# A change to a kernel

A Trainium2 kernel in raw Bass. Each change is traced through the code before it is run; then its result is given, and at the end why.

## The inputs

From the reference program:

~~~python
D_MODEL = 1024
BATCH = 1
SEQ = 512
DEPTH = 1
CHUNK = 64
Q_BLOCK = 128
SB_HEADS = 8
SB_HD = 64
SB_DIM = SB_HEADS * SB_HD
ML_HEADS = 4
ML_HD = 128
ML_DIM = ML_HEADS * ML_HD
CONV_W = 4
MEM_LEN = 256
MEM_HEADS = 4
MEM_HD = 128
MEM_DIM = MEM_HEADS * MEM_HD
N_BRANCH = 3
N_KEYS = 128
N_EXPERTS = N_KEYS * N_KEYS
PEER_HEADS = 8
PEER_QDIM = 256
PEER_HALF = PEER_QDIM // 2
PEER_TOPK = 16
PEER_BLOCK = 128
EPS = 1e-6
IN_COLS = 3 * SB_DIM + 3 * ML_DIM + 2 * ML_HEADS + ML_DIM + MEM_DIM + N_BRANCH * D_MODEL
kernel_name = "hybrid_stickbreak_mlstm_memxattn_peer"
_drawn_inputs = setup_inputs
def setup_inputs(seed: int = 0) -> dict:
    key = jax.random.key(seed)
    ks = jax.random.split(key, 26)
    def nrm(k, shape, scale):
        return jax.random.normal(k, shape, jnp.float32) * scale
    L = DEPTH
    return {
        "x": nrm(ks[0], (BATCH, SEQ, D_MODEL), 1.0),
        "mem": nrm(ks[1], (BATCH, MEM_LEN, D_MODEL), 1.0),
        "g_mix": 1.0 + nrm(ks[2], (L, D_MODEL), 0.1),
        "w_in": nrm(ks[3], (L, D_MODEL, IN_COLS), D_MODEL ** -0.5),
        "b_igate": nrm(ks[4], (L, ML_HEADS), 0.1),
        "b_fgate": 3.0 + nrm(ks[5], (L, ML_HEADS), 0.5),
        "conv_w": nrm(ks[6], (L, CONV_W, 2 * ML_DIM), 0.5),
        "conv_b": nrm(ks[7], (L, 2 * ML_DIM), 0.02),
        "ml_norm_g": 1.0 + nrm(ks[8], (L, ML_HD), 0.1),
        "mem_norm_g": 1.0 + nrm(ks[9], (L, D_MODEL), 0.1),
        "w_mem_kv": nrm(ks[10], (L, D_MODEL, 2 * MEM_DIM), D_MODEL ** -0.5),
        "q_norm_g": 1.0 + nrm(ks[11], (L, MEM_HD), 0.1),
        "k_norm_g": 1.0 + nrm(ks[12], (L, MEM_HD), 0.1),
        "w_sb_o": nrm(ks[13], (L, SB_DIM, D_MODEL), SB_DIM ** -0.5),
        "w_ml_o": nrm(ks[14], (L, ML_DIM, D_MODEL), ML_DIM ** -0.5),
        "w_mem_o": nrm(ks[15], (L, MEM_DIM, D_MODEL), MEM_DIM ** -0.5),
        "b_gate": nrm(ks[16], (L, N_BRANCH * D_MODEL), 0.1),
        "w_out": nrm(ks[17], (L, D_MODEL, D_MODEL), D_MODEL ** -0.5),
        "g_ffn": 1.0 + nrm(ks[18], (L, D_MODEL), 0.1),
        "w_peer_q": nrm(ks[19], (L, D_MODEL, PEER_HEADS * PEER_QDIM), D_MODEL ** -0.5),
        "peer_k1": nrm(ks[20], (L, PEER_HEADS, N_KEYS, PEER_HALF), PEER_HALF ** -0.5),
        "peer_k2": nrm(ks[21], (L, PEER_HEADS, N_KEYS, PEER_HALF), PEER_HALF ** -0.5),
        "peer_u": nrm(ks[22], (L, N_EXPERTS, D_MODEL), D_MODEL ** -0.5),
        "peer_v": nrm(ks[23], (L, N_EXPERTS, D_MODEL), 0.5),
    }
def setup_inputs(seed=0):
    import zlib
    import numpy as np
    out = dict(_drawn_inputs(seed))
    spreads = {}
    factors = {'b_igate': 64.0, 'conv_b': 3.348, 'q_norm_g': 3.16, 'k_norm_g': 3.259}
    for name, (base, spread) in spreads.items():
        noise = np.random.default_rng([zlib.crc32(name.encode()), seed]).standard_normal(out[name].shape)
        drawn = base * np.exp(spread * noise) if base else spread * noise
        out[name] = __import__('jax').numpy.asarray(drawn.astype(out[name].dtype))
    for name, factor in factors.items():
        out[name] = (out[name] * factor).astype(out[name].dtype)
    return out
~~~

## The kernel

This version passes the check below. Parts that the changes do not touch are left out, as marked.

~~~python
from contextlib import ExitStack
import concourse.bass as bass
import numpy as np
from concourse import mybir
F32 = mybir.dt.float32
F32R = mybir.dt.float32r
BF16 = mybir.dt.bfloat16
U32 = mybir.dt.uint32
ALU = mybir.AluOpType
ACT = mybir.ActivationFunctionType
AX = mybir.AxisListType
P = 128
T = 512
TT = T // P
D = 1024
KD = D // P
MEM = 256
MT = MEM // P
SBH, SBD = 8, 64
MLH = 4
NH = 4
HD = 128
BANK = 512
CAUSAL_AT = [0, 512, 1024, 896]
# ... lines 25 to 30 left out
NEG = -3.0e38
GT = 8
PAIR = 2
# ... lines 34 to 39 stand in the diff
N_GATE = N_TOP + PER_BLOCK * (NBLK // 4)
PAIRS = SBH // 2
MASKED = -1.0e30
EARLY = (N_GATE + 8, N_GATE + 12, N_GATE + 16)
SPREAD = 128.0
KEEP = 1.0 - 1.0 / SPREAD
I_T, I_IF, I_N, I_KV, I_G, I_BR, I_OUT, I_PQ = 0, 16, 17, 33, 41, 65, 77, 85
ITEMS = 101
# ... lines 48 to 54 stand in the diff
    if n in KV_AT:
        n = I_KV + KV_AT.index(n)
    elif I_KV <= n < I_G + GATES_IN_KV:
        n = I_G + (n - I_KV - 2) // 3
    return n + 1 if n > I_IF else n
EXP_AFTER, TURN_AFTER = (10, 20, 31, 44), (20, 33, 45, 52)
C_MIX, C_MEM, C_FFN, C_BGATE, C_CONVW, C_CONVB, C_MLG, C_QG, C_KG, NCOLS = 0, 8, 16, 24, 48, 80, 88, 89, 90, 91
def at_least(eng, sem, value):
    if isinstance(value, int) and value <= 0:
        return
    eng.wait_ge(sem, value)
def build(nc, A, out, gates_dram, pre_dram, acts_dram):
    ctx = ExitStack()
    with ctx:
        def sb(name, cols, dt=F32, rows=P):
            return ctx.enter_context(nc.sbuf_tensor(name, [rows, cols], dt))
        def sem(name):
            return ctx.enter_context(nc.semaphore(name))
        ident = sb("ident", P)
# ... lines 74 to 76 left out
        eps_col = sb("eps_col", 1)
# ... lines 78 to 81 left out
        roots = sb("roots", 64)
# ... lines 83 to 87 left out
        def carve(name, at, size, dt=F32):
# ... lines 89 to 99 left out
        w_raw = carve("w_raw", 14336, 4096)
# ... lines 101 to 127 left out
        pre_stage = carve("pre_stage", 5120, 1024)
# ... lines 129 to 166 left out
        xr4 = parts(xT_r, KD, T)
# ... lines 168 to 173 left out
        raw3 = w_raw.rearrange("p (s c) -> p s c", c=D)
        wr4 = w_r.rearrange("p (s w c) -> p s w c", s=2, w=2)
# ... lines 176 to 200 left out
        r_abs, r_f, r_lf, r_b, r_a, r_max, r_m, r_zero = (row(n) for n in range(8))
# ... lines 202 to 236 left out
        ps = ctx.enter_context(nc.psum_tensor("ps", [P, 8 * BANK], F32))
        def bank(b, n=1):
# ... lines 239 to 244 stand in the diff
        squared, rooted, scaled = sem("squared"), sem("rooted"), sem("scaled")
        turned, xT_hi, xT_out, memT_hi, memT_out = (
            sem("turned"), sem("xT_hi"), sem("xT_out"), sem("memT_hi"), sem("memT_out"))
# ... lines 248 to 254 stand in the diff
        pre_stored = [sem(f"pre_stored{s}") for s in range(2)]
        pre_back = [sem(f"pre_back{s}") for s in range(4)]
        y_hi, y_lo, m_hi, m_lo = sem("y_hi"), sem("y_lo"), sem("m_hi"), sem("m_lo")
        if_ln = sem("if_ln")
        rows_made, thr_made, cols_turned, cols_out = sem("rows_made"), sem("thr_made"), sem("cols_turned"), sem("cols_out")
# ... lines 260 to 287 left out
        u_hi, u_done, gelu_done = sem("u_hi"), sem("u_done"), sem("gelu_done")
        u_lo, u_lo_dve = sem("u_lo"), sem("u_lo_dve")
# ... lines 290 to 296 stand in the diff
                eng.wait_ge(w_lo_dve, made_by_dve + 1)
            elif not isinstance(n, int) or n >= 0:
                eng.wait_ge(w_lo_ready, n + (1 - made_by_dve))
        def wait_low_u(eng, n):
            if isinstance(n, int) and n < N_TOP:
                at_least(eng, u_lo, n + 1)
            else:
                eng.wait_ge(u_lo_dve, n - (N_TOP - 1))
        block = ctx.enter_context(nc.Block())
        @block.gpsimd
        def _(pool):
            pool.memset(ident[:, :], 0.0).then_inc(const_set, 1)
            pool.memset(neg_tri[:, :], -1.0).then_inc(const_set, 1)
            pool.memset(neg_ones[:, :], -1.0).then_inc(const_set, 1)
            pool.memset(eps_col[:, :], EPS).then_inc(const_set, 1)
# ... lines 312 to 322 left out
            def keep_causal(buf, done):
# ... lines 324 to 327 left out
                ins.then_inc(done, 1)
            def low_ws(base, count):
# ... lines 330 to 336 stand in the diff
                    with pool.Fori(0, count // 4) as o:
# ... lines 338 to 344 stand in the diff
            for h in range(MLH):
                pool.wait_ge(e_ready, h + 1)
                keep_causal(ew[h], e_masked)
            low_ws(I_G + 18, I_PQ + 1 - I_G - 18)
            pool.wait_ge(h_normed, 2 * TT)
            low_ws(I_PQ + 1, ITEMS - I_PQ - 1)
            pool.wait_ge(w_lo_ready, ITEMS - len(DVE_LOW))
            pool.iota(iota3, pattern=[[1, NKEYS], [0, PAIR]], base=0, channel_multiplier=0,
                      allow_small_or_imprecise_dtypes=True).then_inc(const_made, 1)
            for n in range(N_TOP):
                pool.wait_ge(u_hi, n + 1)
                pool.tensor_tensor(u2[n % 4][:, 1, :], u_raw[n % 4], u2[n % 4][:, 0, :].bitcast(F32),
                                   ALU.subtract).then_inc(u_lo, 1)
        @block.sync
# ... lines 359 to 365 stand in the diff
            load_item(0, 0)
            sp.dma_start(cols[:, :], A["cols"]).then_inc(params_in, 16)
            sp.dma_start(bif[:, :], A["bif"]).then_inc(params_in, 16)
            for s in range(1, 4):
                load_item(s, s)
# ... lines 371 to 377 stand in the diff
                load_item(I_IF + s, s)
            with sp.Fori((I_IF + 4) // 4, (I_KV - 1) // 4) as i:
                for s in range(4):
                    load_item(i * 4 + s, s, 1)
            sp.wait_ge(rows_made, 1)
            sp.dma_start(acts_dram[0, 0:4, :], r_max).then_inc(max_out, 16)
            loaded = I_KV - 1
            for m in range(24):
                while loaded <= gate_at(m) + 4:
                    load_item(loaded, loaded % 4)
# ... lines 388 to 392 left out
                sp.wait_ge(pre_out, m + 1)
                sp.dma_start(pre_dram[m // 2, :, (m % 2) * T:(m % 2 + 1) * T],
                             pre_stage[:, (m % 2) * T:(m % 2 + 1) * T]).then_inc(pre_stored[m % 2], 16)
# ... lines 396 to 433 left out
            sp.wait_ge(item_done, I_OUT)
            for n in range(2):
                load_u(n, n)
            sp.wait_ge(hT_done, KD)
# ... lines 438 to 488 left out
            with sp.Fori(1, NCH // 2 - 1) as j:
# ... lines 490 to 500 left out
            sp.wait_ge(stored, 16 * (TT + 1))
        @block.tensor
# ... lines 503 to 511 stand in the diff
                        pe.wait_ge(landed, k + 1)
                    for ww, wa in PARTS:
                        ins = pe.matmul(bank(b), wr4[:, s, ww, k * P:(k + 1) * P], act[:, wa, k, :],
                                        start=k == 0 and ww + wa == 0, stop=k == KD - 1 and ww == 1)
                ins.then_inc(item_done, 1)
            def n_item(n, s, j, b0, act, tiles, landed=None):
                take_item(n)
                for k in range(2):
                    if landed is not None:
                        pe.wait_ge(landed, (2 * j + k) // 2 + 1)
                    for t in range(tiles):
                        for ww, wa in PARTS:
                            ins = pe.matmul(bank(b0 + t), act[:, wa, 2 * j + k, t * P:(t + 1) * P],
                                            wr4[:, s, ww, k * BANK:(k + 1) * BANK],
                                            start=j == 0 and k == 0 and ww + wa == 0,
                                            stop=j == 3 and k == 1 and ww == 1, skip_group_check=True)
# ... lines 528 to 533 stand in the diff
                    ins = turn(bank(k)[:, i * P:(i + 1) * P], xs3[:, i, k * P:(k + 1) * P])
                    if i == TT - 1:
                        ins.then_inc(turned, 1)
            for n in range(4):
                t_item(n, n % 2, n, xr4, landed=xT_out if n == 0 else None)
            pe.wait_ge(scaled, TT + MT)
            for k in range(KD):
                for i in range(MT):
                    ins = turn(bank(4 + k // 2)[:, (k % 2 * MT + i) * P:(k % 2 * MT + i + 1) * P],
                               mems3[:, i, k * P:(k + 1) * P])
                ins.then_inc(turned, 1)
            with pe.Fori(1, I_IF // 4) as i:
                for s in range(4):
# ... lines 547 to 553 stand in the diff
                elif b == 1:
                    pe.wait_ge(proj_out, I_IF)
                    pe.wait_ge(rows_made, 1)
                elif b >= 2:
                    pe.wait_ge(n_out, (b - 1) * TT)
                for j in range(4):
                    n = I_N + 4 * b + j
# ... lines 561 to 569 stand in the diff
                for j in range(4):
                    n = KV_AT[4 * b + j]
                    n_item(n, n % 2, j, (4, 2)[b], mr4, MT)
# ... lines 573 to 577 left out
            def turn_rows():
                pe.wait_ge(thr_made, 1)
                pe.wait_ge(y_out, PAIRS - 1)
                for i, r in enumerate((r_a, r_m)):
                    for t in range(TT):
                        at = (i * TT + t) * 4
                        ins = turn(bank(6)[:, at:at + 4], r[:, t * P:(t + 1) * P], 4)
                ins.then_inc(cols_turned, 1)
            def causal(s, kt, q0=None):
                q0 = kt if q0 is None else q0
                at = s * 3 * BANK + CAUSAL_AT[kt] + (q0 - kt) * P
# ... lines 589 to 605 left out
            def sb_suffix(h):
                for w, made in enumerate((keep_hi, keep_lo)):
                    pe.wait_ge(made, h + 1)
                    for kt in range(TT):
                        upto = TT if h < 2 else min(kt + 2, TT)
                        for k2 in range(kt, upto):
                            behind = rest_r if h >= 2 and kt else ones_r
# ... lines 613 to 646 left out
            def ml_values(h):
                pe.wait_ge(w_ready, h + 1)
                for t in range(TT):
                    at = (h % 2 * 3 + t // 2) * BANK + (t % 2) * (HD + 1)
# ... lines 651 to 662 left out
            pe.wait_ge(num_out, MLH)
# ... lines 664 to 674 left out
            def mem_scores(h):
                at_least(pe, mexp_ready, h - 1)
                for t in range(TT):
                    at = (h % 2) * 2 * BANK + t * MEM
# ... lines 679 to 711 left out
            def branch(b):
                pe.wait_ge(y_lo, b + 1)
                for i in range(4):
                    n, b0 = I_BR + i, 2 * i
                    take_item(b * 4 + n, len(DVE_LOW))
                    if isinstance(b, int) and b == 0:
                        pe.wait_ge(*((mlT_out, 2), (mlT_out, MLH), (mpT_out, NH), (my_out, NH))[i])
                    else:
                        pe.wait_ge(br_used, b * 8 + (2 * i - 6))
                    for e in range(2):
                        for k in range(4):
                            for ww, wa in PARTS:
                                at = (wa * 4 + k) * T
# ... lines 725 to 807 left out
            pe.wait_ge(x2_made, KD)
# ... lines 809 to 812 left out
            def gate_group(g, s):
                pe.wait_ge(oh_ready, g + 1)
                at_least(pe, gate_out, g if s % 4 == 0 else g - 2)
                for q in range(GT):
                    for w in range(2):
                        at = (2 + 2 * (s % 4 % 3)) * BANK + q * P
# ... lines 819 to 840 left out
            def landed(s):
# ... lines 842 to 860 left out
        def _(act):
            steps = [0]
            def link(ins):
                steps[0] += 1
                ins.then_inc(act_step, 1)
                act.wait_ge(act_step, steps[0])
# ... lines 867 to 872 left out
            for dst, src in ((tri_r, neg_tri[:, :]), (ones_r, neg_ones[:, :]), (ident_bf, ident[:, :]), (mask_bf, mask)):
                act.activation(dst, src, ACT.Copy).then_inc(sb_consts, 1)
            def root_x(i):
                act.activation(roots[:, i:i + 1], sums[:, i:i + 1], ACT.Sqrt, bias=eps_col[:, :],
                               scale=1.0 / D).then_inc(rooted, 1)
# ... lines 878 to 887 left out
            def mem_norm():
# ... lines 889 to 891 left out
                act.activation(roots[:, TT:S_Q], sums[:, TT:S_Q], ACT.Sqrt, bias=eps_col[:, :],
                               scale=1.0 / D).then_inc(rooted, 1)
            def high_w(n, q):
                act.wait_ge(w_in[q], (n // 4 + 1) * 16 if isinstance(n, int) else n * 4 + (16 - 4 * q))
# ... lines 896 to 902 stand in the diff
                act.activation(xr4[:, 0, k, :], bank(k), ACT.Copy,
                               scale=cols[:, C_MIX + k:C_MIX + k + 1]).then_inc(xT_hi, 1)
            for n in range(4):
                act.wait_ge(item_done, n + 1)
                act.activation(projT3[:, n, :], bank(n), ACT.Copy, scale=SBD ** -0.5).then_inc(proj_out, 1)
                high_w(n + 2, (n + 2) % 4)
                if n == 0:
                    mem_norm()
            def project(i, last=False):
                for s in range(4):
                    act.wait_ge(item_done, i * 4 + (s + 1))
                    act.activation(projT[:, bass.ds((i * 4 + s) * T, T)], bank(s), ACT.Copy).then_inc(proj_out, 1)
                    if last and s == 2:
                        act.wait_ge(if_in, 16)
                        act.wait_ge(w_in[I_IF % 4], (I_IF // 4 + 1) * 16)
                        link(act.activation(raw3[:, I_IF % 4, :].rearrange("p (k c) -> p k c", c=P)[:, :, 32:32 + MLH],
                                            wf_raw.rearrange("p (k c) -> p k c", c=MLH), ACT.Copy))
                    high_w(i * 4 + (s + 2), (s + 2) % 4)
            with act.Fori(1, I_IF // 4 - 1) as i:
                project(i)
# ... lines 923 to 937 stand in the diff
                        act.activation(projT3[:, 8 + g, :], conv_out[:, g % 2, :], ACT.Silu).then_inc(silu_done, 1)
            for n in range(I_KV + 2, gate_at(2) + 4):
                high_w(n, n % 4)
            act.wait_ge(qk_squared, 2)
            act.activation(roots[:, S_Q:S_ML], sums[:, S_Q:S_ML], ACT.Sqrt, bias=eps_col[:, :],
                           scale=1.0 / HD).then_inc(qk_rooted, 1)
            high_w(I_G + 4, (I_G + 4) % 4)
            high_w(I_G + 5, (I_G + 5) % 4)
            def region(s):
                return ps[:, s * 3 * BANK:s * 3 * BANK + CAUSAL]
            def ln_pair(p):
                act.wait_ge(z_ready, p + 1)
                for h in range(2):
                    step(act.activation(lk[h], region(h), ACT.Abs))
# ... lines 952 to 960 stand in the diff
            def hi_part(h):
                act.wait_ge(*((keep_ready, h + 1) if h < 2 else (keep_summed, h - 1)))
                act.activation(lkr[0][h % 2], lk[h % 2], ACT.Copy).then_inc(keep_hi, 1)
            def exp_part(h):
                act.wait_ge(suffix_done, h + 1)
                at_least(act, y_done, h // 2)
                act.activation(aw[h % 2], region(h % 2), ACT.Exp).then_inc(a_ready, 1)
# ... lines 968 to 973 stand in the diff
                hi_part(2 * p)
                hi_part(2 * p + 1)
                high_ws(n, n + 1)
# ... lines 977 to 982 stand in the diff
            high_ws(I_G + 18, I_G + 19)
            act.activation(ml_o, ml_o, ACT.Sigmoid).then_inc(sig_o, 1)
            high_ws(I_G + 20, I_G + 21)
            act.wait_ge(ml_squared, 1)
            act.activation(roots[:, S_ML:S_H], sums[:, S_ML:S_H], ACT.Sqrt, bias=eps_col[:, :],
                           scale=1.0 / HD).then_inc(ml_rooted, 1)
            high_ws(I_G + 22)
            act.wait_ge(qk_normed, 1)
            for h in range(NH):
                act.wait_ge(qkT_done, h + 1)
                act.activation(mem_qT3[:, h, :], bank(h), ACT.Copy, scale=qg_scaled[:, 0:1]).then_inc(qkT_out, 1)
            act.wait_ge(qkT_done, NH + 1)
            act.activation(mem_kT, bank(4, 2), ACT.Copy, scale=cols[:, C_KG:C_KG + 1]).then_inc(qkT_out, 1)
            act.wait_ge(y_out, PAIRS)
            act.activation(y_r[:, 0:2048], y_sbT, ACT.Copy).then_inc(y_hi, 1)
            high_ws(I_G + 23)
            def mem_exp(h):
                act.wait_ge(mmax_ready, h + 1)
                at_least(act, mpT_done, h - 1)
                for t in range(TT):
                    at = (h % 2) * 2 * BANK + t * MEM
# ... lines 1004 to 1010 left out
            for h in range(NH):
                act.wait_ge(mpT_done, h + 1)
                at_least(act, my_done, h - 1)
                act.activation(probsT[:, h % 2, :, :], bank(4, 2).rearrange("p (m t) -> p m t", t=T),
                               ACT.Copy).then_inc(mpT_out, 1)
# ... lines 1016 to 1019 left out
            for h in range(MLH):
                act.wait_ge(mlT_done, h + 1)
                act.activation(yT[1][:, h, :], bank(h), ACT.Copy, scale=cols[:, C_MLG:C_MLG + 1]).then_inc(mlT_out, 1)
            act.wait_ge(mlT_out, MLH)
            act.activation(y_r[:, 4096:6144], y_mlT, ACT.Copy).then_inc(y_hi, 1)
            act.wait_ge(my_out, NH)
            act.wait_ge(y_lo, 2)
            act.activation(y_r[:, 8192:10240], y_memT, ACT.Copy).then_inc(y_hi, 1)
# ... lines 1028 to 1030 left out
            def merged_hi(q):
                act.wait_ge(gated, 10 + 2 * q)
                act.activation(merged_r[:, q * D:(q + 1) * D], mergedT[:, q * D:(q + 1) * D], ACT.Copy).then_inc(m_hi, 1)
# ... lines 1034 to 1055 left out
            for t in range(TT):
                c_ = slice(S_H + t, S_H + t + 1)
                link(square_h(1, t))
                act.activation(roots[:, c_], sums[:, c_], ACT.Sqrt, bias=sums[:, S_H + 8 + t:S_H + 9 + t],
                               scale=1.0 / D).then_inc(h_rooted, 1)
            high_w(I_PQ + 1, (I_PQ + 1) % 4)
            for k in range(KD):
                act.wait_ge(hT_done, k + 1)
                g_ = cols[:, C_FFN + k:C_FFN + k + 1]
                act.activation(hr4[:, 0, k, :], bank(k), ACT.Copy, scale=g_).then_inc(hT_hi, 1)
            def score_copy(g, s):
                act.wait_ge(score_done, g + 1)
                at_least(act, score_used, g - 1)
                act.activation(sc3[:, s % 2, :], bank(4 + s % 2), ACT.Copy).then_inc(score_out, 1)
            def high_u(n, s):
                act.wait_ge(u_in[s], (n - s) * 4 + 16 if isinstance(n, int) else n * 4 + (16 - 4 * s))
                at_least(act, u_done, n - 3)
                act.activation(u2[s][:, 0, :], u_raw[s], ACT.Copy, scale=KEEP).then_inc(u_hi, 1)
            def queries(i, last=False):
                for s in range(4):
                    act.wait_ge(item_done, i * 4 + (I_PQ + s + 1))
                    at_least(act, score_done, i * 4 + (s - 3))
                    act.activation(qryT3[:, s, :], bank(s), ACT.Copy).then_inc(pq_out, 1)
# ... lines 1079 to 1093 left out
            act.wait_ge(item_done, ITEMS)
            high_u(1, 1)
            score_copy(15, 15)
            def gate_exp(t):
                act.wait_ge(cand_top, t + 1)
                act.activation(lists[t % 2].gate, lists[t % 2].gate, ACT.Exp).then_inc(cand_exp, 1)
# ... lines 1100 to 1106 left out
            def gate_copy(g, i):
                act.wait_ge(gate_done, g + 1)
                act.activation(stage4[:, i // 4 % 2, :, (i % 4) * GT:(i % 4 + 1) * GT],
                               bank(2 + 2 * (i % 4 % 3), 2).rearrange("p (q k) -> p k q", k=NKEYS),
                               ACT.Copy).then_inc(gate_out, 1)
# ... lines 1112 to 1129 left out
            def prepare(n, s):
                act.wait_ge(v_in[s], (n - s) * 4 + 16 if isinstance(n, int) else n * 4 + (16 - 4 * s))
                at_least(act, down_done, n - 3)
                act.activation(v2[s][:, 0, :], vr[:, s, :], ACT.Copy, scale=KEEP).then_inc(v_hi, 1)
                act.wait_ge(w_full, n + 1)
                act.activation(w2[:, s, 0, :], wf[:, s % 2, :], ACT.Copy, scale=1.0 / SPREAD).then_inc(w_hi, 1)
# ... lines 1136 to 1145 left out
            with act.Fori(1, NCH) as c:
# ... lines 1147 to 1149 left out
        def _(dve):
            steps = [0]
            def link(ins):
                steps[0] += 1
                ins.then_inc(dve_step, 1)
                dve.wait_ge(dve_step, steps[0])
            dve.wait_ge(const_made, 4)
            dve.tensor_tensor(rest_r, neg_ones[:, :], neg_tri[:, :], ALU.subtract).then_inc(rest_made, 1)
# ... lines 1158 to 1167 stand in the diff
                dve.wait_ge(xT_hi, k + 1)
                dve.scalar_tensor_tensor(out=xr4[:, 1, k, :], in0=bank(k), scalar=cols[:, C_MIX + k:C_MIX + k + 1],
                                         in1=xr4[:, 0, k, :].bitcast(F32), op0=ALU.mult,
                                         op1=ALU.subtract).then_inc(xT_out, 1)
            dve.wait_ge(rooted, TT + 1)
            link(dve.reciprocal(rstd[:, TT:S_Q], roots[:, TT:S_Q]))
# ... lines 1174 to 1176 left out
            for k in range(KD):
                g_ = cols[:, C_MEM + k:C_MEM + k + 1]
                dve.wait_ge(turned, KD + k // 2 * 2 + 2)
# ... lines 1180 to 1182 left out
                dve.scalar_tensor_tensor(out=mr4[:, 1, k, :], in0=src, scalar=g_,
                                         in1=mr4[:, 0, k, :].bitcast(F32), op0=ALU.mult,
                                         op1=ALU.subtract).then_inc(memT_out, 1)
            def conv(g):
                dve.wait_ge(proj_out, 8 + g + 1)
                at_least(dve, silu_done, g - 1)
                x_, y_ = projT3[:, 8 + g, :], conv_out[:, g % 2, :]
                w = [cols[:, C_CONVW + g * 4 + k:C_CONVW + g * 4 + k + 1] for k in range(4)]
                link(dve.tensor_scalar(y_, x_, w[3], cols[:, C_CONVB + g:C_CONVB + g + 1], ALU.mult, ALU.add))
                for k in range(3):
                    lag = 3 - k
                    ins = dve.scalar_tensor_tensor(out=y_[:, lag:T], in0=x_[:, 0:T - lag], scalar=w[k],
                                                   in1=y_[:, lag:T], op0=ALU.mult, op1=ALU.add)
# ... lines 1196 to 1201 stand in the diff
            link(dve.tensor_tensor(r_lf, r_f, r_abs, ALU.subtract))
# ... lines 1203 to 1214 stand in the diff
                conv(2 * b + 1)
                dve.wait_ge(item_done, I_N + 4 * b + 4)
                for t in range(TT):
# ... lines 1218 to 1223 left out
                    if b == 3 and t == 1:
                        low_w(I_KV + 1)
            low_w(I_KV + 2)
            dve.wait_ge(n_out, 4 * TT)
            link(dve.tensor_tensor(qk_squares[:, 0:2048], mem_q, mem_q, ALU.mult))
            dve.tensor_reduce(sums[:, S_Q:S_K], qk_squares[:, 0:2048].rearrange("p (g c) -> p g c", c=HD), AX.X,
                              ALU.add).then_inc(qk_squared, 1)
# ... lines 1231 to 1237 stand in the diff
                dst = mem_k3 if t < MT else mem_v3
                dve.tensor_copy(dst[:, t % MT, :], bank((4, 2)[t // MT] + t % MT)).then_inc(n_out, 1)
            take_gate(0)
            low_w(I_KV + 4)
            low_w(I_KV + 5)
# ... lines 1243 to 1246 left out
            dve.tensor_reduce(sums[:, S_K:S_ML], qk_squares[:, 2048:3072].rearrange("p (g c) -> p g c", c=HD), AX.X,
                              ALU.add).then_inc(qk_squared, 1)
            take_gate(1)
            low_w(I_KV + 7)
# ... lines 1251 to 1267 left out
            def keep(h):
                dve.wait_ge(ln_ready, h + 1)
                dve.scalar_tensor_tensor(out=lk[h % 2], in0=region(h % 2), scalar=0.0, in1=lk[h % 2],
                                         op0=ALU.max, op1=ALU.add).then_inc(keep_ready, 1)
# ... lines 1272 to 1274 left out
                for k in (2, 1):
                    at = CAUSAL_AT[k] + P
# ... lines 1277 to 1281 left out
            def low_part(h):
                dve.wait_ge(keep_hi, h + 1)
                dve.tensor_tensor(lkr[1][h % 2], lk[h % 2], lkr[0][h % 2].bitcast(F32), ALU.subtract).then_inc(keep_lo, 1)
# ... lines 1285 to 1322 left out
            def divide(h):
# ... lines 1324 to 1331 left out
                for t in range(TT):
                    at = (h % 2 * 3 + t // 2) * BANK + (t % 2) * (HD + 1)
# ... lines 1334 to 1343 left out
            dve.wait_ge(num_out, MLH)
            link(dve.tensor_tensor(squares, y_ml, y_ml, ALU.mult))
            dve.tensor_reduce(sums[:, S_ML:S_H], squares.rearrange("p (g c) -> p g c", c=HD), AX.X,
                              ALU.add).then_inc(ml_squared, 1)
# ... lines 1348 to 1369 left out
            dve.tensor_tensor(y_r[:, 2048:4096], y_sbT, y_r[:, 0:2048].bitcast(F32), ALU.subtract).then_inc(y_lo, 1)
# ... lines 1371 to 1382 left out
            for b in (1, 2):
                dve.wait_ge(y_hi, b + 1)
                dve.tensor_tensor(y_r[:, b * 4096 + 2048:(b + 1) * 4096], (y_sbT, y_mlT, y_memT)[b],
                                  y_r[:, b * 4096:b * 4096 + 2048].bitcast(F32), ALU.subtract).then_inc(y_lo, 1)
# ... lines 1387 to 1400 left out
            def merged_lo(q):
                dve.wait_ge(m_hi, q + 1)
                dve.tensor_tensor(merged_r[:, 4096 + q * D:4096 + (q + 1) * D], mergedT[:, q * D:(q + 1) * D],
                                  merged_r[:, q * D:(q + 1) * D].bitcast(F32), ALU.subtract).then_inc(m_lo, 1)
# ... lines 1405 to 1413 left out
            def add_x(b, t):
                c_ = slice(b * BANK, (b + 1) * BANK)
                dve.tensor_tensor(h3[:, t, c_], bank(4 * b + t), xa3[:, t, c_], ALU.add).then_inc(h_out, 1)
# ... lines 1417 to 1423 left out
            dve.wait_ge(item_done, I_OUT + 4)
# ... lines 1425 to 1427 left out
            dve.tensor_scalar(sums[:, S_H + 8:S_H + 12], sums[:, S_H + 4:S_H + 8], 1.0 / D, EPS, ALU.mult,
                              ALU.add).then_inc(h_biased, 1)
            for t in range(TT):
                if t < TT - 1:
                    dve.wait_ge(out_tile, t + 1)
                else:
                    dve.wait_ge(item_done, I_OUT + 8)
# ... lines 1435 to 1439 left out
            for k in range(KD):
                g_ = cols[:, C_FFN + k:C_FFN + k + 1]
                dve.wait_ge(hT_hi, k + 1)
                dve.scalar_tensor_tensor(out=hr4[:, 1, k, :], in0=bank(k), scalar=g_, in1=hr4[:, 0, k, :].bitcast(F32),
                                         op0=ALU.mult, op1=ALU.subtract).then_inc(hT_out, 1)
            for k in range(KD):
                dve.wait_ge(hT_out, k + 1)
                dve.scalar_tensor_tensor(out=x2[:, k, :], in0=hr4[:, 1, k, :].bitcast(F32), scalar=SPREAD,
                                         in1=hr4[:, 0, k, :].bitcast(F32), op0=ALU.mult,
                                         op1=ALU.add).then_inc(x2_made, 1)
            def top16(vals, idx, width, src, src2):
                n = len(vals)
                def at(x, g):
# ... lines 1453 to 1485 left out
            def winners(t):
                L = lists[t % 2]
                b_ = best_v.rearrange("p (h r) -> p h r", r=TOPK)
                dve.tensor_tensor(L.gate.rearrange("p (h r) -> p h r", r=TOPK), b_,
                                  b_[:, :, 0:1].broadcast_to([P, PH, TOPK]), ALU.subtract).then_inc(cand_top, 1)
# ... lines 1491 to 1513 left out
            def take_lists(t):
# ... lines 1515 to 1518 left out
                dve.tensor_tensor(e_bf[:, 3, c_], bank(2)[:, 2 * P:3 * P], e_bf[:, 2, c_],
                                  ALU.subtract).then_inc(list_out, 1)
# ... lines 1521 to 1534 left out
            def one_hots(g, i):
                s, t0 = i % 8, g * GT
                at_least(dve, gate_done, g - 7)
# ... lines 1538 to 1543 left out
                at_least(dve, oh_ready, g)
                dve.tensor_tensor(oh_spare, iota4, rows_of(1), ALU.is_equal).then_inc(e2_ready, 1)
                dve.wait_ge(e2_ready, g + 1)
                dve.tensor_tensor(oh_tiles[3 * s + 1], oh_spare, rows_of(2), ALU.mult)
                dve.tensor_tensor(oh_tiles[3 * s + 2], oh_spare, rows_of(3), ALU.mult).then_inc(oh_ready, 1)
            def low_u(n, s):
# ... lines 1550 to 1559 stand in the diff
                    n = j * PER_BLOCK + (N_TOP + 3 * b)
# ... lines 1561 to 1567 stand in the diff
            gate_blocks(NBLK // 4 - 1, 3)
            for n in range(N_GATE - 2, N_GATE + 1):
                low_u(n, n % 4)
            def prepare_four(c, par, first=0, last=CH):
                for s in range(first, last):
# ... lines 1573 to 1576 left out
                    at_least(dve, w_lo, n - 1)
# ... lines 1578 to 1581 left out
                    dve.tensor_tensor(v2[s][:, 1, :], vr[:, s, :], v2[s][:, 0, :].bitcast(F32),
                                      ALU.subtract).then_inc(v_lo, 1)
                    dve.wait_ge(w_hi, n + 1)
                    dve.scalar_tensor_tensor(out=w2[:, s, 1, :], in0=w2[:, s, 0, :].bitcast(F32),
                                             scalar=-KEEP * SPREAD, in1=wf[:, s % 2, :], op0=ALU.mult,
                                             op1=ALU.add).then_inc(w_lo, 1)
# ... lines 1588 to 1598 left out
            for q in range(TT - 1):
                dve.wait_ge(tile_done, q + 1)
                dve.scalar_tensor_tensor(out=h3[:, q, :], in0=bank(2 * q, 2), scalar=SPREAD, in1=h3[:, q, :],
                                         op0=ALU.mult, op1=ALU.add).then_inc(flushed, 1)
            for h in range(2):
                c_ = slice(h * BANK, (h + 1) * BANK)
                dve.wait_ge(tile_done, TT + h)
                dve.scalar_tensor_tensor(out=h3[:, TT - 1, c_], in0=bank(2 * TT - 2 + h), scalar=SPREAD,
                                         in1=h3[:, TT - 1, c_], op0=ALU.mult, op1=ALU.add).then_inc(flushed, 1)
# ... lines 1608 to 1657 left out
~~~

## The check

Each version is built for the chip and then run in the instruction-level simulator with its race detector on. The run must end, and the outputs must be finite and agree with the reference within bounds. A version can fail by a data race, a semaphore race, a deadlock, NaN or inf, wrong values, a read of memory that it has not written, or a refusal by the build. The simulator fills memory that was never written with NaN and refuses most reads of bytes that still belong to an earlier tile.

## Change 1, to the kernel above

~~~diff
--- before.py
+++ after.py
@@ -34,6 +34,7 @@
 BLK = 32
 NBLK = T // BLK
 CH = 4
+WARM_TURNS = 32
 NCH = NKEYS // CH
 RING, N_PRE = 0, NKEYS
 N_TOP, PER_BLOCK = 56, 12
@@ -48,7 +49,10 @@
 PARTS = ((0, 0), (0, 1), (1, 0))
 KV_AT = (33, 34, 36, 37, 39, 40, 42, 43)
 GATES_IN_KV = 4
-DVE_LOW = tuple(I_KV + d for d in (1, 2, 4, 5, 7, 8, 10, 11))
+GATE_ASIDE = 5
+def gate_bank(m):
+    return 6 if m == GATE_ASIDE else 7
+DVE_LOW = (0, I_IF + 1) + tuple(I_KV + d for d in (1, 2, 4, 5, 7, 8, 10, 11))
 def gate_at(m):
     return I_KV + 2 + 3 * m if m < GATES_IN_KV else I_G + m
 def weights_of(n):
@@ -239,6 +243,7 @@
             return ps[:, b * BANK:(b + n) * BANK]
         const_set, const_made = sem("const_set"), sem("const_made")
         max_out, max_in, if_in, f_row = sem("max_out"), sem("max_in"), sem("if_in"), sem("f_row")
+        if_low, f_sum = sem("if_low"), sem("f_sum")
         params_in, keys_in, xa_in = sem("params_in"), sem("keys_in"), sem("xa_in")
         x_in = [sem(f"x_in{i}") for i in range(TT)]
         mem_in = sem("mem_in")
@@ -248,7 +253,7 @@
         act_step, dve_step, pool_step = sem("act_step"), sem("dve_step"), sem("pool_step")
         w_in = [sem(f"w_in{s}") for s in range(4)]
         w_hi_ready, w_lo_ready, item_done = sem("w_hi_ready"), sem("w_lo_ready"), sem("item_done")
-        w_lo_dve = sem("w_lo_dve")
+        w_lo_dve, w_one_hi = sem("w_lo_dve"), sem("w_one_hi")
         h_half, h_biased = sem("h_half"), sem("h_biased")
         proj_out, n_out, pq_out, h_out, out_tile = sem("proj_out"), sem("n_out"), sem("pq_out"), sem("h_out"), sem("out_tile")
         pre_out, sig_done, br_used, gated = sem("pre_out"), sem("sig_done"), sem("br_used"), sem("gated")
@@ -290,7 +295,7 @@
         v_hi, v_lo, w_full, w_hi, w_lo = sem("v_hi"), sem("v_lo"), sem("w_full"), sem("w_hi"), sem("w_lo")
         down_done, tile_done, flushed, stored = sem("down_done"), sem("tile_done"), sem("flushed"), sem("stored")
         CONSTS = 6
-        def wait_low_w(eng, n, made_by_dve=0):
+        def wait_low_w(eng, n, made_by_dve=1):
             if isinstance(n, int):
                 made_by_dve = sum(d < n for d in DVE_LOW)
             if isinstance(n, int) and n in DVE_LOW:
@@ -330,7 +335,7 @@
                 def four(o, m):
                     for q in range(m):
                         n = base + q
-                        pool.wait_ge(w_hi_ready, o * 4 + (n + 1))
+                        pool.wait_ge(w_hi_ready, o * 4 + n)
                         pool.tensor_tensor(wr4[:, n % 2, 1, :], raw3[:, n % 4, :], wr4[:, n % 2, 0, :].bitcast(F32),
                                            ALU.subtract).then_inc(w_lo_ready, 1)
                 if count >= 4:
@@ -338,7 +343,20 @@
                         four(o, 4)
                 if count % 4:
                     four(count // 4, count % 4)
-            low_ws(0, I_KV + 1)
+            pool.wait_ge(w_in[1], 16)
+            pool.wait_ge(w_lo_dve, 1)
+            pool.tensor_copy(wr4[:, 1, 0, :], raw3[:, 1, :]).then_inc(w_one_hi, 1)
+            pool.wait_ge(w_one_hi, 1)
+            pool.tensor_tensor(wr4[:, 1, 1, :], raw3[:, 1, :], wr4[:, 1, 0, :].bitcast(F32),
+                               ALU.subtract).then_inc(w_lo_ready, 1)
+            low_ws(2, I_IF - 2)
+            pool.wait_ge(w_hi_ready, I_IF)
+            raw_k = raw3[:, I_IF % 4, :].rearrange("p (k c) -> p k c", c=P)
+            hi_k = wr4[:, I_IF % 2, 0, :].rearrange("p (k c) -> p k c", c=P)
+            for i, done in ((0, if_low), (32, w_lo_ready)):
+                pool.tensor_tensor(hi_k[:, :, 64 + i:64 + i + MLH], raw_k[:, :, i:i + MLH],
+                                   hi_k[:, :, i:i + MLH].bitcast(F32), ALU.subtract).then_inc(done, 1)
+            low_ws(I_IF + 2, I_KV - 1 - I_IF)
             for n in (I_KV + 3, I_KV + 6, I_KV + 9):
                 low_ws(n, 1)
             low_ws(I_KV + 12, I_G + 6 - I_KV)
@@ -359,7 +377,7 @@
         def _(sp):
             for i in range(TT):
                 sp.dma_start(xs3[:, i, :], A["x"][i * P:(i + 1) * P, :]).then_inc(x_in[i], 16)
-            def load_item(n, s, skip=0, made_by_dve=0):
+            def load_item(n, s, skip=0, made_by_dve=1):
                 wait_low_w(sp, n - 4, made_by_dve)
                 w = weights_of(n) if isinstance(n, int) else n + skip
                 sp.dma_start(raw3[:, s, :], A["w"][w]).then_inc(w_in[s], 16)
@@ -371,7 +389,9 @@
             sp.dma_start(mems3, A["mem"].rearrange("(t p) d -> p t d", p=P)).then_inc(mem_in, 16)
             sp.dma_start(wf_raw.rearrange("p (k c) -> p k c", c=MLH),
                          A["w"][I_IF + 1].rearrange("p (k c) -> p k c", c=P)[:, :, 0:MLH]).then_inc(if_in, 16)
-            with sp.Fori(1, I_IF // 4) as i:
+            for n in range(4, 8):
+                load_item(n, n % 4)
+            with sp.Fori(2, I_IF // 4) as i:
                 for s in range(4):
                     load_item(i * 4 + s, s)
             for s in range(4):
@@ -503,9 +523,9 @@
         def _(pe):
             def turn(dst, src, rows_=P):
                 return pe.transpose(dst, src, ident[0:rows_, 0:rows_])
-            def take_item(n, made_by_dve=0):
+            def take_item(n, made_by_dve=1):
                 wait_low_w(pe, n, made_by_dve)
-            def t_item(n, s, b, act, landed=None, made_by_dve=0):
+            def t_item(n, s, b, act, landed=None, made_by_dve=1):
                 take_item(n, made_by_dve)
                 for k in range(KD):
                     if landed is not None:
@@ -528,6 +548,8 @@
                 ins.then_inc(item_done, 1)
             pe.wait_ge(const_set, CONSTS)
             pe.wait_ge(const_made, 4)
+            for i in range(WARM_TURNS):
+                turn(bank(7)[:, 0:P], ident[:, :])
             for i in range(TT):
                 pe.wait_ge(scaled, i + 1)
                 for k in range(KD):
@@ -547,7 +569,13 @@
                     pe.wait_ge(proj_out, i * 4 + (s - 3))
                     t_item(i * 4 + s, s % 2, s, xr4)
             pe.wait_ge(proj_out, I_IF - 3)
-            t_item(I_IF, 0, 0, xr4)
+            take_item(I_IF)
+            pe.wait_ge(if_low, 1)
+            for k in range(KD):
+                for wa in range(2):
+                    ins = pe.matmul(bank(0), wr4[:, I_IF % 2, 0, k * P:(k + 1) * P], xr4[:, wa, k, :],
+                                    start=k == 0 and wa == 0, stop=k == KD - 1 and wa == 1)
+            ins.then_inc(item_done, 1)
             for b in range(4):
                 if b == 0:
                     pe.wait_ge(memT_out, KD)
@@ -561,9 +589,9 @@
                     n_item(n, n % 2, j, 4 * (1 - b % 2), xr4, TT)
             pe.wait_ge(n_out, 3 * TT)
             def gate_item(m):
-                at_least(pe, pre_out, m)
+                at_least(pe, pre_out, m - (m == GATE_ASIDE))
                 n = gate_at(m)
-                t_item(n, n % 2, 7, xr4)
+                t_item(n, n % 2, gate_bank(m), xr4)
             for b in range(2):
                 if b == 1:
                     pe.wait_ge(n_out, 4 * TT)
@@ -896,7 +924,6 @@
                 at_least(act, item_done, n - 1)
                 act.activation(wr4[:, q % 2, 0, :], raw3[:, q, :], ACT.Copy).then_inc(w_hi_ready, 1)
             high_w(0, 0)
-            high_w(1, 1)
             act.wait_ge(params_in, 32)
             for k in range(KD):
                 act.wait_ge(turned, k + 1)
@@ -923,15 +950,18 @@
             project(I_IF // 4 - 1, last=True)
             high_w(I_N + 1, (I_N + 1) % 4)
             act.wait_ge(item_done, I_N)
-            act.activation(r_zero, bank(0)[32:32 + MLH, :], ACT.Copy).then_inc(f_row, 1)
-            act.wait_ge(f_row, 1)
+            for dst, at in ((r_zero, 32), (r_f, 96), (r_max, 64)):
+                act.activation(dst, bank(0)[at:at + MLH, :], ACT.Copy).then_inc(f_row, 1)
+            act.wait_ge(f_sum, 1)
             link(act.activation(r_abs, r_zero, ACT.Abs, bias=bif[:, 1:2]))
             link(act.activation(r_abs, r_abs, ACT.Exp, scale=-1.0))
+            high_w(I_N + 2, (I_N + 2) % 4)
             act.activation(r_abs, r_abs, ACT.Ln, bias=1.0).then_inc(if_ln, 1)
             for b in range(4):
                 for j in range(4):
                     n = I_N + 4 * b + j + 2
-                    high_w(n, n % 4)
+                    if n > I_N + 2:
+                        high_w(n, n % 4)
                     if j >= 2:
                         g = 2 * b + j - 2
                         act.wait_ge(conv_done, g + 1)
@@ -952,9 +982,6 @@
                 for h in range(2):
                     act.wait_ge(act_step, steps[0] - 1)
                     step(act.activation(lk[h], lk[h], ACT.Exp, scale=-1.0))
-                if p == 0:
-                    act.wait_ge(rows_made, 1)
-                    act.activation(r_m, r_m, ACT.Exp, scale=-1.0).then_inc(thr_made, 1)
                 for h in range(2):
                     act.wait_ge(act_step, steps[0] - 1 + h)
                     act.activation(lk[h], lk[h], ACT.Ln, bias=1.0).then_inc(ln_ready, 1)
@@ -968,6 +995,7 @@
             def high_ws(*ns):
                 for n in ns:
                     high_w(n, n % 4)
+            act.activation(roots[:, 61:62], eps_col[:, :], ACT.Exp)
             for p in range(PAIRS):
                 ln_pair(p)
                 n = I_G + GATES_IN_KV + 3 * p + 2
@@ -977,6 +1005,9 @@
                 exp_part(2 * p)
                 exp_part(2 * p + 1)
                 high_ws(n + 2)
+                if p == 0:
+                    act.wait_ge(rows_made, 1)
+                    act.activation(r_m, r_m, ACT.Exp, scale=-1.0).then_inc(thr_made, 1)
             for h in range(MLH):
                 act.wait_ge(d_ready, h + 1)
                 act.activation(ew[h], ew[h], ACT.Exp, scale=-1.0).then_inc(e_ready, 1)
@@ -1158,10 +1189,15 @@
             dve.wait_ge(x_in[1], 16)
             dve.scalar_tensor_tensor(out=work[:, D:2 * D], in0=xs3[:, 1, :], scalar=1.0, in1=xs3[:, 1, :], op0=ALU.mult,
                                      op1=ALU.mult, accum_out=sums[:, 1:2]).then_inc(squared, 1)
+            def low_w(n):
+                dve.wait_ge(w_hi_ready, max(n, 1))
+                dve.tensor_tensor(wr4[:, n % 2, 1, :], raw3[:, n % 4, :], wr4[:, n % 2, 0, :].bitcast(F32),
+                                  ALU.subtract).then_inc(w_lo_dve, 1)
             for i in range(TT):
                 dve.wait_ge(rooted, i + 1)
                 link(dve.reciprocal(rstd[:, i:i + 1], roots[:, i:i + 1]))
                 dve.tensor_scalar(xs3[:, i, :], xs3[:, i, :], rstd[:, i:i + 1], None, ALU.mult).then_inc(scaled, 1)
+            low_w(0)
             dve.wait_ge(params_in, 32)
             dve.tensor_scalar(qg_scaled[:, :], cols[:, C_QG:C_QG + 1], HD_SCALE, None, ALU.mult).then_inc(q_scaled, 1)
             for k in range(KD):
@@ -1196,6 +1232,9 @@
                     if k < 2:
                         link(ins)
                 ins.then_inc(conv_done, 1)
+            low_w(I_IF + 1)
+            dve.wait_ge(f_row, 3)
+            dve.tensor_tensor(r_zero, r_zero, r_f, ALU.add).then_inc(f_sum, 1)
             dve.wait_ge(if_ln, 1)
             link(dve.tensor_scalar(r_f, r_zero, bif[:, 1:2], 0.0, ALU.add, ALU.min))
             dve.memset(r_zero, 0.0)
@@ -1203,12 +1242,9 @@
             link(dve.tensor_tensor_scan(r_b, r_lf, r_zero, 0.0, ALU.add, ALU.add))
             link(dve.scalar_tensor_tensor(out=r_a, in0=bank(0)[0:4, :], scalar=bif[:, 0:1], in1=r_b,
                                           op0=ALU.add, op1=ALU.subtract))
+            link(dve.tensor_tensor(r_a, r_a, r_max, ALU.add))
             link(dve.tensor_tensor_scan(r_max, r_a, r_a, 0.0, ALU.max, ALU.max))
             dve.tensor_tensor(r_m, r_b, r_max, ALU.add).then_inc(rows_made, 1)
-            def low_w(n):
-                dve.wait_ge(w_hi_ready, n + 1)
-                dve.tensor_tensor(wr4[:, n % 2, 1, :], raw3[:, n % 4, :], wr4[:, n % 2, 0, :].bitcast(F32),
-                                  ALU.subtract).then_inc(w_lo_dve, 1)
             natural = [sb_v3, None, ml_o3, mem_q3]
             for b in range(4):
                 conv(2 * b)
@@ -1231,7 +1267,7 @@
             def take_gate(m):
                 dve.wait_ge(item_done, gate_at(m) + 1)
                 at_least(dve, pre_stored[m % 2], m // 2 * 16)
-                dve.tensor_scalar(pre_stage[:, (m % 2) * T:(m % 2 + 1) * T], bank(7),
+                dve.tensor_scalar(pre_stage[:, (m % 2) * T:(m % 2 + 1) * T], bank(gate_bank(m)),
                                   cols[:, C_BGATE + m:C_BGATE + m + 1], None, ALU.add).then_inc(pre_out, 1)
             def take_kv(t):
                 dve.wait_ge(item_done, KV_AT[4 * (t // MT) + 3] + 1)
@@ -1550,10 +1586,10 @@
                 dve.wait_ge(u_hi, n + 1)
                 dve.tensor_tensor(u2[s][:, 1, :], u_raw[s], u2[s][:, 0, :].bitcast(F32),
                                   ALU.subtract).then_inc(u_lo_dve, 1)
-            def four_hots(g, i, low):
+            def four_hots(g, i, low, behind=1):
                 for d in range(4):
                     one_hots(g + d, i + d)
-                    if d == 1:
+                    if d == behind:
                         low()
             def gate_blocks(j, last=4):
                 for b in range(last):
@@ -1561,7 +1597,7 @@
                     low_u(n + 1, (3 * b + 1) % 4)
                     four_hots(j * 16 + (4 * b + 4), 4 * b + 4, lambda: low_u(n + 2, (3 * b + 2) % 4))
                     low_u(n + 3, (3 * b + 3) % 4)
-            four_hots(0, 0, lambda: low_u(N_TOP, N_TOP % 4))
+            four_hots(0, 0, lambda: low_u(N_TOP, N_TOP % 4), 3)
             gate_blocks(0)
             with dve.Fori(1, NBLK // 4 - 1) as j:
                 gate_blocks(j)
~~~

### Trace

1. Hunks in order.
- Constants: `WARM_TURNS`, `gate_bank` (bank 6 for m = 5), and `DVE_LOW` gains 0 and 17.
- New semaphores: `if_low`, `f_sum`, `w_one_hi`.
- `wait_low_w`: symbolic default `made_by_dve` goes 0 → 1.
- Pool: waits `w_hi_ready` at n; makes both parts of item 1; makes narrow lows for item 16; skips item 17.
- SP: default becomes 1; items 4..7 are loaded statically.
- PE: warm transposes into bank 7; item 16 takes 16 matmuls; gate 5 goes to bank 6.
- ACT: `high_w(1)` dropped; three row copies; `high_w(19)` earlier; a spare Exp into `roots[:, 61:62]`; threshold Exp later.
- DVE: `low_w` moved up, serves 0 and 17; `f_sum` add; `r_max` add; gate bank; `four_hots` placement.

2. High counts. ACT makes 0, 2, 3, 4, ..., so after item n ≥ 2 `w_hi_ready` is n. For item 0 it is 1. `dve.wait_ge(w_hi_ready, max(n, 1))` gives 1 for item 0 and 17 for item 17. Pool waits 2 for item 2, 18 for item 18. All agree.

3. Low counts for integer items. Pool makes 1..15 (counts 1..15), then 16 with `w_lo_ready` → 16, then `low_ws(18, 16)` makes 18..33. Item 18 therefore brings 17. For n = 18 two DVE items lie below, so the wait is 18 + 1 − 2 = 17. For n = 17, `w_lo_dve` ≥ 2. For n = 0, `w_lo_dve` ≥ 1. At the end 101 − 10 = 91, matching `ITEMS - len(DVE_LOW)`: 32 through item 33, three for 36, 39, 42, fourteen for 45..58 and 42 for 59..100.

4. Does item 1 race? Pool waits `w_in[1]` ≥ 16 and `w_lo_dve` ≥ 1, writes `wr4[:, 1, 0, :]`, and waits `w_one_hi` before reading it. PE item 1 waits `w_lo_ready` ≥ 1, which follows both. Load 5 into raw slot 1 also waits for 1. `high_w(3)`, the next writer of that high part, waits `item_done` ≥ 2. Closed.

5. The first symbolic loops. PE `Fori(1, 4)` covers items 4..15. Only item 0 among earlier ones is DVE's, so the wait is n. SP `Fori(2, 4)` loads 8..15 and waits for items 4..11 at counts 4..11. Both fit. The static loads 16..19 wait 12..15. Closed.

6. The second SP loop is `Fori((I_IF + 4) // 4, (I_KV - 1) // 4)`, i = 5, 6, 7, with `load_item(i * 4 + s, s, 1)`. The third argument is `skip`; `made_by_dve` takes its new default 1. The index passed to the wait is 16..27.
- Load 20, slot 0: waits `w_lo_ready` ≥ 16. Item 16's second Pool subtraction gives 16. Its first has also finished reading: each Q7 core takes its share of instructions in turn, and the wait is on completion over all cores.
- Load 21, slot 1: must wait for the reader of item 17. Wait is `w_lo_ready` ≥ 17. Count 17 is item 18, by Pool.
- Load 22: 18, item 19. Load 31: 27, item 28. These are one item late but item n − 3 is already loaded, so no cycle.

7. Is item 17's low reading ordered before load 21 by another way? The reader is DVE `low_w(I_IF + 1)`: `wr4[:, 1, 1, :]` from `raw3[:, 1, :]`, incrementing only `w_lo_dve`. SP has no wait on `w_lo_dve` between the static load 4 and this loop. Tracing count 17 backwards: Pool item 18 waits `w_hi_ready` ≥ 18. ACT's `high_w(18)` waits its DMA and `item_done` ≥ 17. That is PE item 16, which waits `w_lo_ready` ≥ 16, `if_low` and `proj_out` ≥ 13. None waits for DVE's item 17. PE takes `w_lo_dve` ≥ 2 only for item 17 itself, which would raise `item_done` to 18. The `f_sum` wait comes after `high_w(18)` in ACT's stream, so it does not gate it either.

8. ACT's reading of raw slot 1 in `high_w(17)` is ordered, since it precedes `high_w(18)` on ACT. The DVE reading is not. DVE is normally prompt, yet nothing printed holds the DMA write of item 21 behind it. The conflict covers `raw3[:, 1, :]`, 4096 bytes per partition: an unordered read and DMA write.

9. Item 16's narrow matmul. Pool writes columns 64..67 and 96..99 after `w_hi_ready` ≥ 16, reading 0..3 and 32..35. PE waits `if_low` and `w_lo_ready` 16. Rows 0/64 and 32/96 hold high and low products; their sums also include the small low × low term. ACT copies begin at partitions 32, 96, 64, quadrant starts. PE writes bank 4 for b = 0 and waits `rows_made` before bank 0 at b = 1. Sound.

10. Rows. DVE waits `f_row` ≥ 3 before `r_zero + r_f`; ACT waits `f_sum`; DVE then waits `if_ln` before touching them again. The `r_a` chain is linked before adding `r_max`. DVE does low 17 before waiting `f_row`, and high 17 comes before those copies, so no deadlock. ACT's moved `high_w(19)` needs `item_done` 18; PE item 17 needs only `memT_out` and the DVE low. It closes.

11. Gate 5 allows one outstanding bank-7 result (`pre_out` ≥ 4) and writes bank 6; gate 6 waits 6. Other users of bank 6 around it are in left-out lines, so this cannot be settled. Warm transposes into bank 7 read `ident` after `const_made`, and PE writes land in order. `roots` has 64 columns, so 61 is in range; its printed uses end below 50.

12. `thr_made` comes later, but PE's `turn_rows` also waits `y_out` ≥ 3, so the printed lines show no cycle. `four_hots(..., 3)` only makes the first low u after the fourth one-hot; those first groups need no gate result. No fault.

13. Ranking: the certain missing order is load 21 against DVE's low part of item 17. A detector that judges by ordering reports it; one that needs actual overlap may miss it, as DVE probably finishes before Pool's item 18. Values would then be right. The forecast is a data race on `raw3` slot 1.

Verdict before the run: it fails with a data race (chance of passing: 24 in 100).

### Result

The version failed with a data race.

~~~text
RaceCondition: Single-core race (core 0)
WRITE(w_raw) without proper synchronization with prior op READ(w_raw) which is DVE instruction #40, but this WRITE is only synchronized with DVE instructions through #23. The current op is SDMA packets on HWDGE queue of SP (qSPDynamicHW) engines 0,1,2,3,4,5,6,7,8,9,10,11,12,13,14,15 (#29 on engine 0).
Prior Instruction I-8966 : DVE TensorTensor wait:S[w_hi_ready]>=17 out=[dt.float32r@w_r_set+3072:[[4096, 128], [1, 1024]]] in=[dt.float32@w_raw_set+1024:[[4096, 128], [1, 1024]], dt.float32@w_r_set+2048:[[4096, 128], [1, 1024]]] op=AluOpType.subtract  update:S[w_lo_dve]++1
Current Instruction I-464 :  SP DMACopy out=[dt.float32@w_raw_set+1024:[[4096, 128], [1, 1024]], R64[SP_bcreg0_lo:SP_bcreg0_hi]] in=[dt.float32@in_w_set:R[SP_tmp_462][[1024, 128], [1, 1024]], R64[SP_bcreg0_lo:SP_bcreg0_hi]] queue=qSPDynamicHW mode=Copy oob_is_err=True cce_op=AluOpType.bypass single_packet=False ant_dge_precooked=True  update:S[w_in1]+=16
~~~

## Trying a fix

Steps 7 and 8 found it: prior I-8966 is `low_w(I_IF + 1)` reading raw slot 1; current I-464 is load 21 in SP's second loop. A repair must make SP wait for `w_lo_dve` at 2, once, before that loop.

~~~diff
--- before.py
+++ after.py
@@ -397,4 +397,5 @@
             for s in range(4):
                 load_item(I_IF + s, s)
+            sp.wait_ge(w_lo_dve, 2)
             with sp.Fori((I_IF + 4) // 4, (I_KV - 1) // 4) as i:
                 for s in range(4):
~~~

Count 2 is item 17's low part, so load 21 follows its read. Load 17 is issued before the wait, and item 17's high part needs only `item_done` 16, so no cycle appears; later integer waits already subtract DVE's items. Loads 22 to 31 wait one Pool item late, which is harmless. The main risk is a hidden conflict of gate 5 in bank 6 with left-out lines. Chance of passing: 78 in 100.

The patched version passed the check.

The pass confirms that one wait for `w_lo_dve` at 2 closes the race and that the check finds no later fault behind it; the patched version was not run on a chip. The patch cures the fault. Load 20 also waits, although its slot needs only item 16. The word "must" in the try is too strict: load 21 issued as an integer item before the loop would take the `w_lo_dve` branch of `wait_low_w` and wait for 2 as well. The risk named for gate 5 in bank 6 was a guess at left-out lines, and the check found nothing there.

## Why change 1 failed

The rule comes from the code and the Trainium skill's DMA page: a DMA engine waits on no semaphore itself, so the engine that issues the load has to be ordered after the completion of the read, by its own wait or through a chain of waits, before it issues. Before the change Pool made item 17's low part too, and the symbolic wait for load 21 asked for 18, which was that item's own count. After the change DVE makes that part and counts it on `w_lo_dve`, while load 21 waits for `w_lo_ready` at 17, which Pool's item 18 brings. A chip could overwrite the slot early; that is not run.

The trace in hindsight. The forecast of the trace was right. Steps 6 and 7 decided it, and both hold. Step 3's recount, 32 + 3 + 14 + 42 = 91, holds too. Step 11 left gate 5's bank 6 open on left-out lines. The patched version keeps that bank and the warm transposes and passes, so in the simulator they do no harm; the chip is not run. Step 13's remark that DVE "probably finishes before Pool's item 18" is a guess about timing. The checker reported the missing order regardless, which settles the step's doubt about a detector that needs overlap.

To carry over. When items move between producers with separate counters, recompute every symbolic wait in a hardware loop whose range includes or follows a moved item. Check which engine's increment meets it, since a constant offset cannot wait on the other counter.
